# A change to a kernel

A Trainium2 kernel in raw Bass for eight cores. Each change is traced through the code before it is run; then its result is given, and at the end why.

## The inputs

From the reference program:

~~~python
D_MODEL = 1024
BATCH = 8
SEQ = 2048
DEPTH = 1
PLE_DIM = 256
POOL_WIDTH = D_MODEL // 2
POOL_GROUPS = 4
POOL_GROUP_DIM = POOL_WIDTH // POOL_GROUPS
POOL_WINDOWS = (2, 4, 8, 16)
SB_HEAD_DIM = 64
SB_HEADS = (D_MODEL // 2) // SB_HEAD_DIM
SB_WIDTH = SB_HEADS * SB_HEAD_DIM
Q_BLOCK = 128
N_BRANCHES = 2
OFF_Q = POOL_WIDTH
OFF_K = OFF_Q + SB_WIDTH
OFF_V = OFF_K + SB_WIDTH
OFF_GATE = OFF_V + SB_WIDTH
IN_WIDTH = OFF_GATE + N_BRANCHES * D_MODEL
N_GROUPS = 4
EXPERTS_PER_GROUP = 8
TOP_K_IN_GROUP = 2
D_EXPERT = D_MODEL // 2
LN_EPS = 1e-5
DEEPNORM_ALPHA = (2.0 * DEPTH) ** 0.25
DEEPNORM_BETA = (8.0 * DEPTH) ** -0.25
def setup_inputs(seed: int = 0) -> dict:
    key = jax.random.key(seed)
    ks = jax.random.split(key, 24)
    L, D = DEPTH, D_MODEL
    def nrm(k, shape, scale):
        return jax.random.normal(k, shape, jnp.float32) * scale
    col_scale = jnp.concatenate([
        jnp.ones((POOL_WIDTH + 2 * SB_WIDTH,), jnp.float32),
        jnp.full((SB_WIDTH,), DEEPNORM_BETA, jnp.float32),
        jnp.ones((N_BRANCHES * D,), jnp.float32)])
    return {
        "x": nrm(ks[0], (BATCH, SEQ, D), 1.0),
        "p": nrm(ks[1], (DEPTH, BATCH, SEQ, PLE_DIM), 1.0),
        "w_in": nrm(ks[2], (L, D, IN_WIDTH), D ** -0.5) * col_scale,
        "w_pool": nrm(ks[3], (L, POOL_GROUPS, POOL_GROUP_DIM, POOL_GROUP_DIM), POOL_GROUP_DIM ** -0.5),
        "pool_scale": 1.0 + nrm(ks[4], (L, POOL_WIDTH), 0.1),
        "w_pu": nrm(ks[5], (L, POOL_WIDTH, D), DEEPNORM_BETA * POOL_WIDTH ** -0.5),
        "w_au": nrm(ks[6], (L, SB_WIDTH, D), DEEPNORM_BETA * SB_WIDTH ** -0.5),
        "w_o": nrm(ks[7], (L, D, D), DEEPNORM_BETA * D ** -0.5),
        "ln1_g": 1.0 + nrm(ks[8], (L, D), 0.02),
        "ln1_b": nrm(ks[9], (L, D), 0.02),
        "w_rg": nrm(ks[10], (L, D, N_GROUPS), D ** -0.5),
        "b_rg": nrm(ks[11], (L, N_GROUPS), 0.01),
        "w_re": nrm(ks[12], (L, N_GROUPS, D, EXPERTS_PER_GROUP), D ** -0.5),
        "b_re": nrm(ks[13], (L, N_GROUPS, EXPERTS_PER_GROUP), 0.01),
        "w_eg": nrm(ks[14], (L, N_GROUPS, EXPERTS_PER_GROUP, D, D_EXPERT), DEEPNORM_BETA * D ** -0.5),
        "w_eu": nrm(ks[15], (L, N_GROUPS, EXPERTS_PER_GROUP, D, D_EXPERT), DEEPNORM_BETA * D ** -0.5),
        "w_ed": nrm(ks[16], (L, N_GROUPS, EXPERTS_PER_GROUP, D_EXPERT, D), DEEPNORM_BETA * D_EXPERT ** -0.5),
        "w_pg": nrm(ks[17], (L, D, D), D ** -0.5),
        "w_pp": nrm(ks[18], (L, PLE_DIM, D), DEEPNORM_BETA * PLE_DIM ** -0.5),
        "ln2_g": 1.0 + nrm(ks[19], (L, D), 0.02),
        "ln2_b": nrm(ks[20], (L, D), 0.02),
    }
~~~

## The kernel

This version passes the check below. Parts that the changes do not touch are left out, as marked.

~~~python
import numpy as np
from contextlib import ExitStack
import concourse.bass as bass
import concourse.mybir as mybir
from concourse.bass_utils import run_bass_kernel_spmd
F32 = mybir.dt.float32
BF16 = mybir.dt.bfloat16
AF = mybir.ActivationFunctionType
ALU = mybir.AluOpType
AX = mybir.AxisListType
S = 2048
D = 1024
NT = S // 128
ALPHA = 2.0 ** 0.25
EPS = 1e-5
NEXP = 32
WIN = (2, 4, 8, 16)
ARENA_KB = 207
CB = 144
HB = CB // 2
CO = 128
NTHR = -(-(S - CB) // CO)
NOV = max(min(n * NTHR, (2 * S - n * (CB - CO + 1)) // CO) for n in range(1, NEXP + 1))
NROW = NEXP * CB + NOV * CO
NSEQ = NEXP + NOV
assert NOV == NEXP - 1
U32 = mybir.dt.uint32
I32 = mybir.dt.int32
T_ONE = 12 + NTHR
T_K = T_ONE + 32
T_E = T_K + 32
T_J = T_E + 32
T_P = T_J + NOV
NTAB = T_P + 1
ZCOL = NROW * D // 128
ZCUT = [(a, min(4096, ZCOL - a)) for a in range(0, ZCOL, 4096)]
assert ZCOL % 1024 == 0
NZ = len(ZCUT) + -(-2 * NOV // 8)
def build():
    nc = bass.Bass("TRN2", target_bir_lowering=False)
    def din(name, shape):
        return nc.dram_tensor(name, list(shape), F32, kind="ExternalInput").ap()
# ... lines 43 to 64 left out
    xs_dram = nc.dram_tensor("xsorted", [NROW, D], BF16).ap()
    ys_dram = nc.dram_tensor("ysorted", [NROW, D], F32).ap()
    acc_dram = nc.dram_tensor("accum", [S, D], F32).ap()
    out_d = nc.dram_tensor("out", [S, D], F32, kind="ExternalOutput").ap()
    with ExitStack() as es:
        arena = es.enter_context(nc.sbuf_tensor("arena", [128, ARENA_KB * 256], F32))
        ps = es.enter_context(nc.psum_tensor("ps", [128, 4096], F32))
        def sem(name):
            return es.enter_context(nc.semaphore(name))
        def R(kb, nkb, dt=F32):
            a = arena[:, int(kb * 256):int((kb + nkb) * 256)]
            return a if dt == F32 else a.bitcast(dt)
        def bank(b, n=1):
            return ps[:, b * 512:(b + n) * 512]
        def k3(ap, k):
            return ap.rearrange("p (k n) -> p k n", k=k)
# ... lines 81 to 91 left out
        XT = k3(R(14, 32, BF16), 8)
        xs = [R(62, 4), R(66, 4)]
        PO = k3(R(46, 16, BF16), 4)
        AO = k3(R(62, 16, BF16), 4)
        QT = k3(R(78, 16, BF16), 4)
# ... lines 97 to 113 left out
        tabs = R(12.25, 0.75)[:, 0:NTAB]
        idbf = R(13, 0.25, BF16)
        zt = R(176, 2, BF16)
        MG = k3(R(78, 32, BF16), 8)
# ... lines 118 to 128 left out
        x1bs = [R(62 + 4 * j, 4) for j in range(3)]
        LOG = k3(R(74, 2.25), NT)
        wr_sb = k3(R(76.5, 1.125), 8)
        tb2 = [R(186, 2), R(188, 2)]
        bnst = [R(13.25, 0.0625)[:, 0:12], R(13.3125, 0.0625)[:, 0:12]]
        STT = k3(R(206, 0.5), NT)
        x1Tfs = [k3(R(190, 4), 8), k3(R(194, 4), 8)]
        XTt = [k3(R(198, 2, BF16), 8), k3(R(200, 2, BF16), 8)]
        sgb = [R(202, 2), R(204, 2)]
        RA, RB = R(46, 2), R(48, 2)
        MA, MB, MC = R(52, 1, BF16), R(53, 1, BF16), R(54, 1, BF16)
        RD, RE_ = R(55, 2), R(57, 2)
        RS = R(59, 3)
        w1g, w2g = R(206.5, 0.0625), R(206.5625, 0.0625)
        idx1, idx2 = R(206.625, 0.0625, U32), R(206.6875, 0.0625, U32)
        widx, oidx = R(206.75, 0.125, U32), R(206.875, 0.125, U32)
        def expert_slot(kb):
            return k3(R(kb, 8, BF16), 8), k3(R(kb + 8, 8, BF16), 8), k3(R(kb + 16, 8, BF16), 4)
        w_b = [expert_slot(110 + 24 * j) for j in range(3)]
        w_o = [expert_slot(78), expert_slot(14)]
        xt_b = [k3(R(46 + 4 * j, 4, BF16)[0:HB, :], 2) for j in range(3)]
        xt_o = [R(58, 2, BF16), R(60, 2, BF16)]
        XTs = [k3(R(62, 2.25, BF16), 8), k3(R(65, 2, BF16), 8)]
        hT = [k3(R(68, 1.125, BF16), 4), k3(R(69.5, 1, BF16), 4)]
        sgx = [[R(71 + 1.125 * d2, kb) for d2 in range(2)] for kb in (1.125, 1)]
        y_b = [k3(R(182 + 8 * j, 8)[0:HB, :], 2) for j in range(2)]
        y_o = [R(198 + 4 * j, 4) for j in range(2)]
        dg = [[R((38 if i < 8 else 102) + i % 8 + 0.5 * q, 0.5) for q in range(2)] for i in range(NT)]
        def xtp(rows):
            return [ps[:, j * 512:(j + 1) * 512].bitcast(BF16)[:, 0:4 * rows].rearrange("p (k n) -> p k n", k=4) for j in range(2)]
        accb = [R(158 + 4 * i, 4) if i < 6 else R(110 + 4 * (i - 6), 4) for i in range(NT)]
        ya = [R(14 + 4 * j, 4) for j in range(6)]
        yb = [R(78 + 4 * j, 4) for j in range(6)]
        ob = [R(46 + 4 * j, 4) for j in range(4)]
        bnst2 = [R(13.25, 0.0625)[:, 0:12], R(13.3125, 0.0625)[:, 0:12]]
        STT2 = k3(R(62, 0.5), NT)
        d_ident = sem("d_ident")
        d_cst = sem("d_cst")
        d_misc = sem("d_misc")
        d_xs = [sem("d_xs0"), sem("d_xs1")]
        s_cbf = sem("s_cbf")
        s_xtp = sem("s_xtp")
        s_xta = sem("s_xta")
# ... lines 172 to 208 left out
        d_xr = [sem("d_xr0"), sem("d_xr1")]
        d_acc = [sem("d_acc0"), sem("d_acc1"), sem("d_acc2")]
        s_y = sem("s_y")
        s_r = sem("s_r")
# ... lines 213 to 241 left out
        d_wd = [sem("d_wd%d" % j) for j in range(3)]
        d_xb = [sem("d_xb%d" % j) for j in range(3)]
        d_xo = [sem("d_xo%d" % j) for j in range(2)]
        d_og = [sem("d_og%d" % j) for j in range(2)]
        d_ou = [sem("d_ou%d" % j) for j in range(2)]
        d_od = [sem("d_od%d" % j) for j in range(2)]
        d_yb = [sem("d_yb%d" % j) for j in range(2)]
        d_yo = [sem("d_yo%d" % j) for j in range(2)]
        s_dg = sem("s_dg")
        s_tr = sem("s_tr")
        s_xta2 = sem("s_xta2")
        s_xtd2 = sem("s_xtd2")
        s_g = sem("s_g")
        s_u = sem("s_u")
        s_sg = sem("s_sg")
        s_h = sem("s_h")
# ... lines 258 to 275 left out
        EV = []
        ca = cd = turn = 0
        for n in range(80):
            if n < 32 and n % 8 >= 4:
                ca += 1
            elif n < 48:
                turn += 1
                if turn % 2:
                    cd += 1
                else:
                    ca += 1
            else:
                ca += 1
                cd += 1
            EV.append((ca, cd))
        NSTEP = [0, 1, 3, 6, 10]
        UN = [(h, hf, kb) for h in range(8) for hf in range(2) for kb in range(8 * hf + 7, -1, -1)]
        NU = len(UN)
        C0 = [max(kb * 128 - hf * 1024, 0) for (h, hf, kb) in UN]
        DIAG = [kb * 128 >= hf * 1024 for (h, hf, kb) in UN]
        FIRST = [kb == 8 * hf + 7 for (h, hf, kb) in UN]
        FILL = [c0 % 512 != 0 for c0 in C0]
# ... lines 298 to 301 left out
        def pieces(c0):
            return [(c0, 512), (512, 1024)] if c0 < 512 else [(c0, 1024)]
        def base(s):
            return s % 2 == 0
        def rows_of(s):
            return CB if base(s) else CO
        def chunks_of(s):
            return [(0, HB), (HB, CB)] if base(s) else [(0, CO)]
        nY = [s // 2 * 3 + s % 2 * 2 for s in range(NSEQ + 1)]
        nDN = [2 * n for n in nY]
        GATES = [(pair, cc, tc) for pair in range(2) for cc in range(4) for tc in range(4)]
        @block.sync
        def _(sp):
# ... lines 315 to 326 left out
            def win_block(dst, cb):
                return sp.dma_start(out=dst, in_=win_d[:, cb * 512:(cb + 1) * 512].rearrange("(k p) n -> p k n", p=128))
# ... lines 329 to 334 left out
            sp.wait_ge(s_zt, 1)
            zrows = xs_dram.rearrange("r d -> (r d)").rearrange("(p n) -> p n", p=128)
            for (a, w) in ZCUT:
                sp.dma_start(out=zrows[:, a:a + w].rearrange("p (r n) -> p r n", n=1024), in_=zt[:, 0:1024].unsqueeze(1).to_broadcast([128, w // 1024, 1024])).then_inc(d_z, 16)
            orows = ys_dram[NEXP * CB:NROW, :].rearrange("(p r) (h n) -> p (r h) n", p=128, h=2)
            for a in range(0, 2 * NOV, 8):
                w = min(8, 2 * NOV - a)
                sp.dma_start(out=orows[:, a:a + w, :], in_=zt.bitcast(F32).unsqueeze(1).to_broadcast([128, w, 512])).then_inc(d_z, 16)
            sp.dma_start(out=tabs, in_=tab_d).then_inc(d_tab, 16)
            sp.wait_ge(s_gp, len(GATES))
            sp.dma_start(out=wr_sb, in_=wr_d.rearrange("(k p) n -> p k n", p=128)).then_inc(d_wr, 16)
            for i in range(NT + 2):
                if i < NT:
                    if i >= 2:
                        sp.wait_ge(s_r, i - 1)
                    sp.dma_start(out=xr[i % 2], in_=x_d[i * 128:(i + 1) * 128, :]).then_inc(d_xr[i % 2], 16)
                if i >= 2:
                    t = i - 2
                    sp.wait_ge(s_acc, 2 * t + 2)
                    sp.dma_start(out=acc_dram[t * 128:(t + 1) * 128, :], in_=x1bs[t % 3]).then_inc(d_acc[t % 3], 16)
            sp.wait_ge(s_x1, NT)
            sp.dma_start(out=g_bc, in_=ln2g_d.partition_broadcast(128)).then_inc(d_ln2, 16)
            sp.dma_start(out=b_bc, in_=ln2b_d.partition_broadcast(128)).then_inc(d_ln2, 16)
            def load_rows(e):
                sp.dma_start(out=xt_b[e % 3], in_=xs_dram[e * CB:(e + 1) * CB, :].rearrange("(p q) n -> p q n", q=2)).then_inc(d_xb[e % 3], 16)
            sp.wait_ge(s_idx, 2)
            sp.wait_ge(d_sc, 16 * 2 * NT)
            for t in range(3):
                sp.wait_ge(d_acc[t], 16 * ((NT - t + 2) // 3))
            for e in range(3):
                load_rows(e)
            for e in range(NEXP):
                if e + 3 < NEXP:
                    sp.wait_ge(s_tr, 2 * e + 1)
                    load_rows(e + 3)
                sp.wait_ge(s_ya, nY[2 * e + 1])
                sp.wait_ge(s_yd, nY[2 * e + 1])
                sp.dma_start(out=ys_dram[e * CB:(e + 1) * CB, :].rearrange("(p q) n -> p q n", q=2), in_=y_b[e % 2]).then_inc(d_yb[e % 2], 16)
                if e >= NEXP - 3:
                    g = e - (NEXP - 3)
                    sp.wait_ge(s_dn, nDN[2 * e + 1])
                    for i in range(6 * g, min(6 * g + 6, NT)):
                        sp.dma_start(out=accb[i], in_=acc_dram[i * 128:(i + 1) * 128, :]).then_inc(d_al[g], 16)
            for i in range(NT):
                sp.wait_ge(n_b, i + 1)
                sp.dma_start(out=out_d[i * 128:(i + 1) * 128, :], in_=ob[i % 4]).then_inc(d_out[i % 4], 16)
            for j in range(4):
                sp.wait_ge(d_out[j], 16 * (NT // 4))
        @block.tensor
        def _(pe):
            pe.wait_ge(d_ident, 16)
            for i in range(NT):
                b = i % 2
                pe.wait_ge(d_xs[b], 16 * (i // 2 + 1))
                if i >= 2:
                    pe.wait_ge(s_xta, i - 1)
                    pe.wait_ge(s_xtd, i - 1)
                for k in range(8):
                    ins = pe.transpose(out=ps[:, b * 1024 + k * 128: b * 1024 + (k + 1) * 128], in_=xs[b][:, k * 128:(k + 1) * 128], identity=ident)
                ins.then_inc(s_xtp, 1)
            def free_bank(n):
                if n >= 8:
                    if EV[n - 8][0]:
                        pe.wait_ge(s_eva, EV[n - 8][0])
                    pe.wait_ge(s_evd, EV[n - 8][1])
            def proj(n, w, m, tc):
                free_bank(n)
                for k in range(8):
                    ins = pe.matmul(bank(n % 8), lhsT=w[:, k, m * 128:(m + 1) * 128], rhs=XT[:, k, tc * 512:(tc + 1) * 512], start=(k == 0), stop=(k == 7))
                ins.then_inc(s_grp, 1)
# ... lines 405 to 433 left out
            def scores(u):
                h, hf, kb = UN[u]
                if u >= 2:
                    pe.wait_ge(s_e, u - 1)
                for (a, b) in pieces(C0[u]):
                    ins = pe.matmul(Zb[u % 2][:, a:b], lhsT=NKTp[:, h, kb * 128:(kb + 1) * 128], rhs=QT[:, h // 2, hf * 1024 + a: hf * 1024 + b], start=True, stop=True)
                ins.then_inc(s_z, 1)
            def sums(u):
                h, hf, kb = UN[u]
                sp_u = SPb[u % 2]
                if DIAG[u]:
                    pe.wait_ge(s_spm, nDIAG[u + 1])
                else:
                    pe.wait_ge(s_sp, u + 1)
                if u >= 1:
# ... lines 449 to 457 left out
            def mix(u):
                h, hf, kb = UN[u]
                if DIAG[u]:
                    pe.wait_ge(s_am, nDIAG[u + 1])
                    if nFILL[u + 1]:
                        pe.wait_ge(s_a0, nFILL[u + 1])
                else:
                    pe.wait_ge(s_a, u + 1)
                if FIRST[u] and nFIRST[u]:
                    pe.wait_ge(s_ao, nFIRST[u])
                for j in range(C0[u] // 512, 2):
# ... lines 469 to 497 left out
            def out_proj(i):
                if i >= 1:
                    pe.wait_ge(s_r, i)
                for hh in range(2):
                    for k in range(8):
                        ins = pe.matmul(bank(hh), lhsT=MG[:, k, i * 128:(i + 1) * 128], rhs=wo_bf[:, k, hh * 512:(hh + 1) * 512], start=(k == 0), stop=(k == 7))
                ins.then_inc(s_y, 1)
            def flip(i):
                pe.wait_ge(s_x1, i + 1)
                if i >= 1:
                    pe.wait_ge(s_ta, 2 * i)
                    pe.wait_ge(s_td, 2 * i)
                for k in range(8):
                    ins = pe.transpose(out=ps[:, 1024 + k * 128: 1024 + (k + 1) * 128], in_=x1bs[i % 3][:, k * 128:(k + 1) * 128], identity=ident)
                ins.then_inc(s_t1, 1)
            def heads(i):
# ... lines 514 to 527 left out
                        pe.wait_ge(s_log, i + 1)
                    for k in range(8):
                        ins = pe.matmul(bank(4 + hh), lhsT=XTt[b][:, k, :], rhs=wpg_bf[:, k, hh * 512:(hh + 1) * 512], start=(k == 0), stop=(k == 7))
                    ins.then_inc(s_pg, 1)
                    if i >= 1:
                        pe.wait_ge(s_tb, 2 * i - hh)
                    for k in range(2):
                        ins = pe.matmul(bank(6 + hh), lhsT=pT[:, k, i * 128:(i + 1) * 128], rhs=wpp_bf[:, k, hh * 512:(hh + 1) * 512], start=(k == 0), stop=(k == 1))
                    ins.then_inc(s_pp, 1)
            for it in range(NT + 2):
                if it < NT:
                    out_proj(it)
                if it >= 2:
                    heads(it - 2)
                if 1 <= it <= NT:
                    flip(it - 1)
            pe.wait_ge(s_mask, 1)
            pe.matmul(bank(0), lhsT=mask01, rhs=MA, start=True, stop=False)
            pe.matmul(bank(0)[:, 32:512], lhsT=ones_bf, rhs=MB[:, 0:480], start=False, stop=True)
            pe.matmul(bank(1)[:, 0:32], lhsT=ones_bf, rhs=MB[:, 480:512], start=True, stop=True).then_inc(s_rank, 1)
            def rows_T(s):
                n = s // 2
                if base(s):
                    pe.wait_ge(d_xb[n % 3], 16 * (n // 3 + 1))
                else:
                    pe.wait_ge(d_xo[n % 2], 16 * (n // 2 + 1))
                if s >= 1:
                    pe.wait_ge(s_xta2, s)
                    pe.wait_ge(s_xtd2, s)
                tp = xtp(rows_of(s))
                for k in range(8):
                    for q, (a, b) in enumerate(chunks_of(s)):
                        rows = xt_b[n % 3][:, q, :] if base(s) else xt_o[n % 2]
                        ins = pe.transpose(out=tp[k // 4][:, k % 4, a:b], in_=rows[:, k * 128:(k + 1) * 128], identity=idbf[0:b - a, 0:b - a])
                ins.then_inc(s_tr, 1)
            def gate_up(s):
                n, rows = s // 2, rows_of(s)
                pe.wait_ge(s_xta2, s + 1)
                pe.wait_ge(s_xtd2, s + 1)
                wg, wu, wd = w_b[n % 3] if base(s) else w_o[n % 2]
                for d2 in range(2):
                    if base(s):
                        pe.wait_ge(d_wg[n % 3], 16 * (n // 3 + 1))
                    else:
                        pe.wait_ge(d_og[n % 2], 16 * (n // 2 + 1))
                    if s >= 1:
                        pe.wait_ge(s_sg, 2 * s + d2 - 1)
                    for c in range(2):
                        for k in range(8):
                            ins = pe.matmul(bank(2 + d2)[:, c * rows:(c + 1) * rows], lhsT=wg[:, k, (2 * d2 + c) * 128:(2 * d2 + c + 1) * 128], rhs=XTs[s % 2][:, k, :], start=(k == 0), stop=(k == 7))
                    ins.then_inc(s_g, 1)
                    if base(s):
                        pe.wait_ge(d_wu[n % 3], 16 * (n // 3 + 1))
                    else:
                        pe.wait_ge(d_ou[n % 2], 16 * (n // 2 + 1))
                    if s >= 1:
                        pe.wait_ge(s_h, 2 * s + d2 - 1)
                    for c in range(2):
                        for k in range(8):
                            ins = pe.matmul(bank(4 + d2)[:, c * rows:(c + 1) * rows], lhsT=wu[:, k, (2 * d2 + c) * 128:(2 * d2 + c + 1) * 128], rhs=XTs[s % 2][:, k, :], start=(k == 0), stop=(k == 7))
                    ins.then_inc(s_u, 1)
            def down(s):
                n = s // 2
                pe.wait_ge(s_h, 2 * s + 2)
                if base(s):
                    pe.wait_ge(d_wd[n % 3], 16 * (n // 3 + 1))
                else:
                    pe.wait_ge(d_od[n % 2], 16 * (n // 2 + 1))
                wd = (w_b[n % 3] if base(s) else w_o[n % 2])[2]
                for m, (a, b) in enumerate(chunks_of(s)):
                    for hh in range(2):
                        if nY[s] + m:
                            pe.wait_ge(s_yd if hh else s_ya, nY[s] + m)
                        for dc in range(4):
                            ins = pe.matmul(bank(6 + hh)[0:b - a, :], lhsT=hT[s % 2][:, dc, a:b], rhs=wd[:, dc, hh * 512:(hh + 1) * 512], start=(dc == 0), stop=(dc == 3))
                        ins.then_inc(s_dn, 1)
            pe.wait_ge(s_idx, 1)
            rows_T(0)
            for s in range(NSEQ + 1):
                if s + 1 < NSEQ:
                    rows_T(s + 1)
                if s < NSEQ:
                    gate_up(s)
                if s >= 1:
                    down(s - 1)
            pe.wait_ge(s_dg, 2 * NT)
            for i in range(NT):
                b = i % 6
                pe.wait_ge(d_al[i // 6], 16 * min(6, NT - i // 6 * 6))
                if i == 0:
                    pe.wait_ge(s_ya, nY[NSEQ])
                    pe.wait_ge(s_yd, nY[NSEQ])
                if i >= 4:
                    pe.wait_ge(n_nrm, i - 3)
                pe.wait_ge(d_ga[b], 16 * (i // 6 + 1))
                pe.wait_ge(d_gb[b], 16 * (i // 6 + 1))
                for hh in range(2):
                    to = bank(i % 4 * 2 + hh)
                    half = slice(hh * 512, (hh + 1) * 512)
                    pe.matmul(to, lhsT=ident, rhs=accb[i][:, half], start=True, stop=False)
                    pe.matmul(to, lhsT=dg[i][0], rhs=ya[b][:, half], start=False, stop=False)
# ... lines 629 to 631 left out
        def _(act):
            for i in range(NT):
                act.wait_ge(s_xtp, i + 1)
                act.copy(out=XT[:, 0:4, i * 128:(i + 1) * 128], in_=k3(bank(2 * (i % 2)), 4)).then_inc(s_xta, 1)
            act.wait_ge(d_misc, 64)
            turn = 0
            for g in range(4):
                for tc in range(4):
                    turn += 1
                    if turn % 2 == 0:
                        act.wait_ge(s_grp, 8 * g + tc + 1)
                        if g:
                            act.wait_ge(s_pooled, g)
                            act.wait_ge(s_edge, NSTEP[g])
                        act.copy(out=up[:, tc * 512:(tc + 1) * 512], in_=bank((8 * g + tc) % 8)).then_inc(s_eva, 1)
                for tc in range(4):
                    n = 8 * g + 4 + tc
                    act.wait_ge(s_grp, n + 1)
                    act.activation(out=PO[:, g, tc * 512:(tc + 1) * 512], in_=bank(n % 8), func=AF.Identity, scale=pscale[:, g:g + 1]).then_inc(s_eva, 1)
            for n in range(32, 48):
                turn += 1
                if turn % 2 == 0:
                    m, tc = (n - 32) // 4, n % 4
                    act.wait_ge(s_grp, n + 1)
                    act.copy(out=QT[:, m, tc * 512:(tc + 1) * 512], in_=bank(n % 8)).then_inc(s_eva, 1)
            act.wait_ge(s_zk, 1)
            for n in range(48, 64):
# ... lines 659 to 662 left out
            for i in range(NT):
                n = 64 + i
                act.wait_ge(s_grp, n + 1)
                act.copy(out=Vp[:, i, :, 0, 0:64], in_=bank(n % 8).rearrange("p (m r d) -> p m r d", m=4, r=2)[:, :, 0, :]).then_inc(s_eva, 1)
            def soft(u):
                c0 = C0[u]
                zb = u % 2
                act.wait_ge(s_z, u + 1)
                act.activation(out=Eb[zb][:, c0:], in_=Zb[zb][:, c0:], func=AF.Exp, scale=-1.0).then_inc(s_e, 1)
                if u >= 2:
                    act.wait_ge(s_pb, u - 1)
                    act.wait_ge(s_s, nADD[u - 1])
                act.wait_ge(s_e, u + 1)
                act.activation(out=SPb[zb][:, c0:], in_=Eb[zb][:, c0:], func=AF.Ln, bias=1.0).then_inc(s_sp, 1)
            def weights(u):
                c0 = C0[u]
                zb = u % 2
                act.wait_ge(s_pb, u + 1)
                if u >= 2:
                    act.wait_ge(s_o, u - 1)
                act.activation(out=Ab[zb][:, c0:], in_=PBp[:, c0:], func=AF.Exp, scale=-1.0).then_inc(s_a, 1)
# ... lines 684 to 696 left out
            for it in range(NT + 2):
                if 1 <= it <= NT:
                    i = it - 1
                    act.wait_ge(s_x1, i + 1)
                    act.copy(out=X1B[:, i, :], in_=x1bs[i % 3]).then_inc(s_xb, 1)
                if it < NT:
                    i = it
                    st = STT[:, i, :]
                    act.wait_ge(s_nb, i + 1)
                    if i >= 3:
                        act.wait_ge(d_acc[i % 3], 16 * (i // 3))
                    act.activation(out=x1bs[i % 3], in_=rbufs[i % 2], func=AF.Identity, scale=st[:, 2:3], bias=st[:, 3:4]).then_inc(s_nrm, 1)
                if it >= 2:
                    i = it - 2
                    for hh in (1, 0):
                        act.wait_ge(s_pg, 2 * i + 2 - hh)
                        if i >= 1:
                            act.wait_ge(s_tb, 2 * i - hh)
                        act.activation(out=sgb[hh], in_=bank(4 + hh), func=AF.Sigmoid).then_inc(s_sgb, 1)
                if 1 <= it <= NT:
                    i = it - 1
                    act.wait_ge(s_t1, i + 1)
                    if i >= 2:
                        act.wait_ge(s_pg, 2 * (i - 1))
                    act.copy(out=XTt[i % 2][:, 0:4, :], in_=k3(bank(2), 4)).then_inc(s_ta, 1)
                    act.wait_ge(s_td, 2 * i + 1)
                    act.copy(out=XTt[i % 2][:, 4:8, :], in_=k3(bank(3), 4)).then_inc(s_ta, 1)
            act.wait_ge(s_ex, 1)
            act.activation(out=RS[:, 64:128], in_=RS[:, 64:128], func=AF.Exp).then_inc(s_exa, 1)
            act.wait_ge(s_ex, 2)
            act.activation(out=RS[:, 32:48], in_=RS[:, 32:48], func=AF.Exp).then_inc(s_exa, 1)
            def rows_a(s):
                act.wait_ge(s_tr, s + 1)
                if s >= 2:
                    act.wait_ge(s_u, 2 * (s - 1))
                act.copy(out=XTs[s % 2][:, 0:4, :], in_=xtp(rows_of(s))[0]).then_inc(s_xta2, 1)
            def silu(s):
                for d2 in range(2):
                    act.wait_ge(s_g, 2 * s + d2 + 1)
                    if s >= 1:
                        act.wait_ge(s_h, 2 * s + d2 - 1)
                    act.activation(out=sgx[s % 2][d2], in_=bank(2 + d2)[:, 0:2 * rows_of(s)], func=AF.Silu).then_inc(s_sg, 1)
            def out_a(s):
                n = s // 2
                if n >= 2:
                    act.wait_ge((d_yb if base(s) else d_yo)[n % 2], 16 * (n // 2))
                for m, (a, b) in enumerate(chunks_of(s)):
                    act.wait_ge(s_dn, nDN[s] + 2 * m + 1)
                    act.copy(out=y_b[n % 2][:, m, 0:512] if base(s) else y_o[n % 2][:, 0:512], in_=bank(6)[0:b - a, :]).then_inc(s_ya, 1)
            rows_a(0)
            for s in range(NSEQ + 1):
                if s + 1 < NSEQ:
                    rows_a(s + 1)
                if s < NSEQ:
                    silu(s)
                if s >= 1:
                    out_a(s - 1)
            for it in range(NT + 1):
                if it < NT:
                    st = STT2[:, it, :]
                    act.wait_ge(n_mv, it + 1)
                    act.activation(out=st[:, 4:5], in_=st[:, 1:2], func=AF.Sqrt, bias=EPS).then_inc(n_sd, 1)
                if it >= 1:
                    i = it - 1
                    st = STT2[:, i, :]
                    act.wait_ge(n_nb, i + 1)
                    if i >= 4:
                        act.wait_ge(d_out[i % 4], 16 * (i // 4))
                    act.activation(out=ob[i % 4], in_=ps[:, i % 4 * 1024:i % 4 * 1024 + 1024], func=AF.Identity, scale=st[:, 2:3], bias=st[:, 3:4]).then_inc(n_nrm, 1)
        @block.vector
        def _(dve):
            for i in range(NT):
                dve.wait_ge(s_xtp, i + 1)
# ... lines 770 to 819 left out
            for u in range(NU):
                h, hf, kb = UN[u]
                c0 = C0[u]
                if kb > 0:
                    if FIRST[u]:
                        dve.wait_ge(s_s0, nFIRST[u + 1])
                    else:
                        dve.wait_ge(s_s, nADD[u])
                    if DIAG[u]:
                        dve.wait_ge(s_spm, nDIAG[u + 1])
                    else:
                        dve.wait_ge(s_sp, u + 1)
                    dve.wait_ge(s_pb, u + 1)
                    dve.tensor_tensor(out=Sb[:, c0:], in0=Sb[:, c0:], in1=SPb[u % 2][:, c0:], op=ALU.add).then_inc(s_s, 1)
                else:
                    pb = (h % 2) * 64
                    dve.wait_ge(s_o, u + 1)
# ... lines 837 to 849 left out
                def then(ins):
                    nonlocal n
                    n += 1
                    ins.then_inc(rstd, 1)
                    dve.wait_ge(rstd, n)
# ... lines 855 to 904 left out
            T = NT
            nq = [0]
            def chain(ins):
                ins.then_inc(s_q, 1)
                nq[0] += 1
                dve.wait_ge(s_q, nq[0])
            def bc(a2, n):
                return a2.unsqueeze(2).to_broadcast([128, T, n])
            def tabrow(o, n, t=T):
                return tabs[:, o:o + n].unsqueeze(1).to_broadcast([128, t, n])
# ... lines 915 to 919 left out
            def first_of(mask, n, o):
                chain(dve.tensor_tensor(out=mask, in0=mask, in1=tabrow(o, n), op=ALU.mult))
                chain(dve.reduce_max(out=gm, in_=mask, axis=AX.X))
                chain(dve.tensor_tensor(out=mask, in0=mask, in1=bc(gm, n), op=ALU.is_equal))
            def four(ap):
                return ap.rearrange("p (t g e) -> p t g e", t=T, g=4)
            def by_group(m8):
                return m8.unsqueeze(2).to_broadcast([128, T, 4, 8])
# ... lines 928 to 948 left out
            for sh in (1, 2, 4, 8):
                w = 32 * sh
                dve.tensor_copy(out=dst[:, 0:w], in_=src[:, 0:w])
                chain(dve.tensor_tensor(out=dst[:, w:512], in0=src[:, w:512], in1=src[:, 0:512 - w], op=ALU.add))
                src, dst = dst, (MC if dst is MB else MB)
            chain(dve.tensor_copy(out=MB, in_=MC))
            dve.tensor_copy(out=MA[:, 0:2], in_=MA[:, 0:2]).then_inc(s_mask, 1)
# ... lines 956 to 971 left out
            chain(dve.tensor_tensor(out=df, in0=ovi, in1=ov, op=ALU.subtract))
            chain(dve.scalar_tensor_tensor(out=df, in0=df, scalar=float(CO), in1=tabs[:, T_K:T_K + 32], op0=ALU.mult, op1=ALU.add))
            rk = bank(0)
            chain(dve.scalar_tensor_tensor(out=RB.rearrange("p (t e) -> p t e", t=T), in0=rk.rearrange("p (t e) -> p t e", t=T), scalar=float(CB),
                                           in1=df.unsqueeze(1).to_broadcast([128, T, 32]), op0=ALU.is_ge, op1=ALU.mult))
            chain(dve.tensor_tensor(out=RB, in0=RB, in1=rk, op=ALU.add))
            chain(dve.tensor_tensor(out=RB.rearrange("p (t e) -> p t e", t=T), in0=RB.rearrange("p (t e) -> p t e", t=T), in1=tabrow(T_E, 32), op=ALU.add))
            chain(dve.tensor_tensor(out=four(RA), in0=four(RB), in1=gm4, op=ALU.mult))
            chain(dve.tensor_tensor(out=four(RD), in0=four(RA), in1=by_group(mk1), op=ALU.mult))
            chain(dve.reduce_sum(out=gm, in_=RD.rearrange("p (t e) -> p t e", t=T), axis=AX.X))
            chain(dve.tensor_tensor(out=four(RE_), in0=four(RA), in1=by_group(mk2), op=ALU.mult))
            chain(dve.reduce_sum(out=m1, in_=RE_.rearrange("p (t e) -> p t e", t=T), axis=AX.X))
            chain(dve.tensor_copy(out=idx1, in_=gm))
            chain(dve.tensor_copy(out=idx2, in_=m1))
            dve.tensor_copy(out=RS[:, 0:1], in_=RS[:, 0:1]).then_inc(s_idx, 1)
            half = (NOV + 1) // 2
            for a in range(0, NOV, half):
                n = min(half, NOV - a)
                c3 = RA[:, 0:n * 32].rearrange("p (j e) -> p j e", e=32)
                chain(dve.tensor_tensor(out=c3, in0=ovi.unsqueeze(1).to_broadcast([128, n, 32]), in1=tabs[:, T_J + a:T_J + a + n].unsqueeze(2).to_broadcast([128, n, 32]), op=ALU.is_le))
                chain(dve.reduce_sum(out=RB[:, a:a + n], in_=c3, axis=AX.X))
            chain(dve.tensor_scalar(out=RB[:, 0:NOV], in0=RB[:, 0:NOV], scalar1=128.0, scalar2=tabs[:, T_P:T_P + 1], op0=ALU.mult, op1=ALU.add))
            chain(dve.tensor_copy(out=widx[:, 0:NOV], in_=RB[:, 0:NOV]))
            tj = tabs[:, T_J:T_J + NOV]
            chain(dve.tensor_scalar(out=RB[:, 0:NOV], in0=tj, scalar1=ovi[:, 31:32], scalar2=float(2 * NROW), op0=ALU.is_ge, op1=ALU.mult))
            chain(dve.scalar_tensor_tensor(out=RB[:, 0:NOV], in0=tj, scalar=float(CO), in1=RB[:, 0:NOV], op0=ALU.mult, op1=ALU.add))
            dve.tensor_scalar(out=oidx[:, 0:NOV], in0=RB[:, 0:NOV], scalar1=tabs[:, T_P:T_P + 1], scalar2=float(NEXP * CB), op0=ALU.add, op1=ALU.add).then_inc(s_idx, 1)
            def rows_d(s):
                dve.wait_ge(s_tr, s + 1)
                if s >= 2:
                    dve.wait_ge(s_u, 2 * (s - 1))
                dve.tensor_copy(out=XTs[s % 2][:, 4:8, :], in_=xtp(rows_of(s))[1]).then_inc(s_xtd2, 1)
            def act_mul(s):
                if s >= 2:
                    dve.wait_ge(s_dn, nDN[s - 1])
                for d2 in range(2):
                    dve.wait_ge(s_u, 2 * s + d2 + 1)
                    dve.wait_ge(s_sg, 2 * s + d2 + 1)
                    dve.tensor_tensor(out=hT[s % 2][:, 2 * d2:2 * d2 + 2, :], in0=k3(bank(4 + d2)[:, 0:2 * rows_of(s)], 2), in1=k3(sgx[s % 2][d2], 2), op=ALU.mult).then_inc(s_h, 1)
            def out_d2(s):
                n = s // 2
                if n >= 2:
                    dve.wait_ge((d_yb if base(s) else d_yo)[n % 2], 16 * (n // 2))
                for m, (a, b) in enumerate(chunks_of(s)):
                    dve.wait_ge(s_dn, nDN[s] + 2 * m + 2)
                    dve.tensor_copy(out=y_b[n % 2][:, m, 512:1024] if base(s) else y_o[n % 2][:, 512:1024], in_=bank(7)[0:b - a, :]).then_inc(s_yd, 1)
            rows_d(0)
            for s in range(NSEQ + 1):
                if s + 1 < NSEQ:
                    rows_d(s + 1)
                if s < NSEQ:
                    act_mul(s)
                if s >= 1:
                    out_d2(s - 1)
            dve.wait_ge(d_ln2, 32)
            for it in range(NT + 2):
                if it < NT:
                    st, bn = STT2[:, it, :], bnst2[it % 2]
                    dve.wait_ge(n_sum, it + 1)
                    dve.bn_stats(out=bn[:, 0:6], in_=bank(it % 4 * 2)).then_inc(n_bn, 1)
                    dve.bn_stats(out=bn[:, 6:12], in_=bank(it % 4 * 2 + 1)).then_inc(n_bn, 1)
                    dve.wait_ge(n_bn, 2 * it + 2)
                    dve.bn_aggr(out=st[:, 0:2], in_=bn).then_inc(n_mv, 1)
                if 1 <= it <= NT:
                    st = STT2[:, it - 1, :]
                    dve.wait_ge(n_sd, it)
                    dve.reciprocal(out=st[:, 2:3], in_=st[:, 4:5]).then_inc(n_rstd, 1)
                    dve.wait_ge(n_rstd, it)
                    dve.scalar_tensor_tensor(out=st[:, 3:4], in0=st[:, 0:1], scalar=-1.0, in1=st[:, 2:3], op0=ALU.mult, op1=ALU.mult).then_inc(n_nb, 1)
                if it >= 2:
# ... lines 1042 to 1047 left out
        def _(pool):
            pool.wait_ge(d_cst, 16)
            pool.tensor_copy(out=cbf_flat, in_=cstf[:, 0:384]).then_inc(s_cbf, 1)
            pool.wait_ge(d_ident, 16)
            pool.tensor_copy(out=idbf, in_=ident).then_inc(s_cbf, 1)
            pool.wait_ge(d_wpool, 16)
            pool.tensor_copy(out=wpool_bf, in_=wpool_st).then_inc(s_wpool, 1)
# ... lines 1055 to 1082 left out
            def fill(u):
                if FIRST[u]:
                    if u:
                        pool.wait_ge(s_pb, u)
                        pool.wait_ge(s_s, nADD[u])
                    pool.memset(Sb, 0.0).then_inc(s_s0, 1)
                if FILL[u]:
                    if u >= 2:
                        pool.wait_ge(s_o, u - 1)
                    c0 = C0[u]
                    pool.memset(Ab[u % 2][:, c0 // 512 * 512:c0], 0.0).then_inc(s_a0, 1)
            def mask_sp(u):
                if DIAG[u]:
                    c0 = C0[u]
                    pool.wait_ge(s_sp, u + 1)
                    pool.tensor_tensor(out=SPb[u % 2][:, c0:c0 + 128], in0=SPb[u % 2][:, c0:c0 + 128], in1=mask01, op=ALU.mult).then_inc(s_spm, 1)
            def mask_a(u):
                if DIAG[u]:
                    c0 = C0[u]
                    pool.wait_ge(s_a, u + 1)
                    pool.tensor_tensor(out=Ab[u % 2][:, c0:c0 + 128], in0=Ab[u % 2][:, c0:c0 + 128], in1=mask01, op=ALU.mult).then_inc(s_am, 1)
# ... lines 1104 to 1114 left out
            def gate_block(slot, cb):
                return pool.dma_start(out=gw[slot], in_=win_d[:, cb * 512:(cb + 1) * 512].rearrange("(k p) n -> p k n", p=128))
# ... lines 1117 to 1133 left out
            def flat(w):
                return w.rearrange("p k n -> p (k n)")
            def load_gate(e):
                pool.dma_start(out=flat(w_b[e % 3][0]), in_=weg_d[e * 128:(e + 1) * 128, :]).then_inc(d_wg[e % 3], 16)
            def load_up(e):
                pool.dma_start(out=flat(w_b[e % 3][1]), in_=weu_d[e * 128:(e + 1) * 128, :]).then_inc(d_wu[e % 3], 16)
            def load_down(e):
                pool.dma_start(out=flat(w_b[e % 3][2]), in_=wed_d[e * 128:(e + 1) * 128, :]).then_inc(d_wd[e % 3], 16)
            def fetch(o, m, w_d, arrived):
                pool.indirect_dma_start(out=flat(w_o[o % 2][m]), out_offset=None, in_=w_d, in_offset=bass.IndirectOffsetOnAxis(ap=widx[:, o:o + 1], axis=0),
                                        bounds_check=last_w, oob_is_err=False).then_inc(arrived[o % 2], 16)
            def fetch_rows(o):
                pool.indirect_dma_start(out=xt_o[o % 2], out_offset=None, in_=xs_dram, in_offset=bass.IndirectOffsetOnAxis(ap=oidx[:, o:o + 1], axis=0),
                                        bounds_check=last_r, oob_is_err=False).then_inc(d_xo[o % 2], 16)
            pool.wait_ge(d_misc, 64)
            for i in range(NT):
# ... lines 1150 to 1168 left out
            for i in range(NT):
                for idx in (idx1, idx2):
                    pool.indirect_dma_start(out=xs_dram, out_offset=bass.IndirectOffsetOnAxis(ap=idx[:, i:i + 1], axis=0), in_=X1B[:, i, :], in_offset=None).then_inc(d_sc, 16)
            pool.wait_ge(s_idx, 2)
            fetch(0, 0, weg_d, d_og)
# ... lines 1174 to 1181 left out
            for i in range(NT):
                for q, w in enumerate((w1g, w2g)):
                    pool.tensor_scalar(out=dg[i][q], in0=ident, scalar1=w[:, i:i + 1], scalar2=None, op0=ALU.mult).then_inc(s_dg, 1)
            for s in range(NSEQ):
                n = s // 2
                pool.wait_ge(s_u, 2 * s + 2)
                if base(s):
                    if n + 3 < NEXP:
                        load_gate(n + 3)
                        load_up(n + 3)
                        pool.wait_ge(s_dn, nDN[s + 1])
                        load_down(n + 3)
                else:
                    if n + 2 < NOV:
                        fetch_rows(n + 2)
                        fetch(n + 2, 0, weg_d, d_og)
# ... lines 1198 to 1201 left out
                    pool.wait_ge(s_yd, nY[s + 1])
                    pool.indirect_dma_start(out=ys_dram, out_offset=bass.IndirectOffsetOnAxis(ap=oidx[:, n:n + 1], axis=0), in_=y_o[n % 2], in_offset=None,
                                            bounds_check=last_r, oob_is_err=False).then_inc(d_yo[n % 2], 16)
            for j in range(2):
                pool.wait_ge(d_yb[j], 16 * ((NEXP - j + 1) // 2))
                pool.wait_ge(d_yo[j], 16 * ((NOV - j + 1) // 2))
            for i in range(NT):
                b = i % 6
                if i >= 6:
                    pool.wait_ge(n_sum, i - 5)
                pool.indirect_dma_start(out=ya[b], out_offset=None, in_=ys_dram, in_offset=bass.IndirectOffsetOnAxis(ap=idx1[:, i:i + 1], axis=0)).then_inc(d_ga[b], 16)
                pool.indirect_dma_start(out=yb[b], out_offset=None, in_=ys_dram, in_offset=bass.IndirectOffsetOnAxis(ap=idx2[:, i:i + 1], axis=0)).then_inc(d_gb[b], 16)
    return nc
def make_tables():
    e = np.arange(32)
    row = np.concatenate([np.arange(4, 0, -1), np.arange(8, 0, -1), CB + CO * np.arange(NTHR), np.ones(32),
                          (NEXP - 1) * CB - CB * e, CB * e, np.arange(NOV)]).astype(np.float32)
    return np.concatenate([np.broadcast_to(row, (128, row.size)), np.arange(128, dtype=np.float32)[:, None]], axis=1).astype(np.float32)
def make_consts():
    j = np.arange(128)
    triU = (j[:, None] >= j[None, :]).astype(np.float32)
    ones = np.ones((128, 128), np.float32)
    mask01 = (j[:, None] < j[None, :]).astype(np.float32)
    rcs = np.zeros((4, 16), np.float32)
    for g, w in enumerate(WIN):
        rcs[g] = 1.0 / np.minimum(np.arange(1, 17), w)
    rcs = np.broadcast_to(rcs.reshape(1, 64), (128, 64))
    return np.ascontiguousarray(np.concatenate([triU, ones, mask01, rcs], axis=1).astype(np.float32))
# ... lines 1230 to 1261 left out
~~~

## The check

Each version is built for the chip and then run in the instruction-level simulator with its race detector on. The run must end, and the outputs must be finite and agree with the reference within bounds. A version can fail by a data race, a semaphore race, a deadlock, NaN or inf, wrong values, a read of memory that it has not written, or a refusal by the build. The simulator fills memory that was never written with NaN and refuses most reads of bytes that still belong to an earlier tile.

## Change 1, to the kernel above

~~~diff
--- before.py
+++ after.py
@@ -146,9 +146,9 @@
             return k3(R(kb, 8, BF16), 8), k3(R(kb + 8, 8, BF16), 8), k3(R(kb + 16, 8, BF16), 4)
         w_b = [expert_slot(110 + 24 * j) for j in range(3)]
         w_o = [expert_slot(78), expert_slot(14)]
-        xt_b = [k3(R(46 + 4 * j, 4, BF16)[0:HB, :], 2) for j in range(3)]
         xt_o = [R(58, 2, BF16), R(60, 2, BF16)]
-        XTs = [k3(R(62, 2.25, BF16), 8), k3(R(65, 2, BF16), 8)]
+        XT_b = [k3(R(46 + 4 * j, 2.25, BF16), 8) for j in range(3)]
+        XT_o = k3(R(65, 2, BF16), 8)
         hT = [k3(R(68, 1.125, BF16), 4), k3(R(69.5, 1, BF16), 4)]
         sgx = [[R(71 + 1.125 * d2, kb) for d2 in range(2)] for kb in (1.125, 1)]
         y_b = [k3(R(182 + 8 * j, 8)[0:HB, :], 2) for j in range(2)]
@@ -356,7 +356,7 @@
             sp.dma_start(out=g_bc, in_=ln2g_d.partition_broadcast(128)).then_inc(d_ln2, 16)
             sp.dma_start(out=b_bc, in_=ln2b_d.partition_broadcast(128)).then_inc(d_ln2, 16)
             def load_rows(e):
-                sp.dma_start(out=xt_b[e % 3], in_=xs_dram[e * CB:(e + 1) * CB, :].rearrange("(p q) n -> p q n", q=2)).then_inc(d_xb[e % 3], 16)
+                sp.dma_start_transpose(out=XT_b[e % 3], in_=xs_dram[e * CB:(e + 1) * CB, :]).then_inc(d_xb[e % 3], 16)
             sp.wait_ge(s_idx, 2)
             sp.wait_ge(d_sc, 16 * 2 * NT)
             for t in range(3):
@@ -365,11 +365,11 @@
                 load_rows(e)
             for e in range(NEXP):
                 if e + 3 < NEXP:
-                    sp.wait_ge(s_tr, 2 * e + 1)
+                    sp.wait_ge(s_u, 4 * e + 2)
                     load_rows(e + 3)
                 sp.wait_ge(s_ya, nY[2 * e + 1])
                 sp.wait_ge(s_yd, nY[2 * e + 1])
-                sp.dma_start(out=ys_dram[e * CB:(e + 1) * CB, :].rearrange("(p q) n -> p q n", q=2), in_=y_b[e % 2]).then_inc(d_yb[e % 2], 16)
+                sp.dma_start(out=ys_dram[e * CB:(e + 1) * CB, :].rearrange("(q p) n -> p q n", q=2), in_=y_b[e % 2]).then_inc(d_yb[e % 2], 16)
                 if e >= NEXP - 3:
                     g = e - (NEXP - 3)
                     sp.wait_ge(s_dn, nDN[2 * e + 1])
@@ -545,25 +545,23 @@
             pe.matmul(bank(0), lhsT=mask01, rhs=MA, start=True, stop=False)
             pe.matmul(bank(0)[:, 32:512], lhsT=ones_bf, rhs=MB[:, 0:480], start=False, stop=True)
             pe.matmul(bank(1)[:, 0:32], lhsT=ones_bf, rhs=MB[:, 480:512], start=True, stop=True).then_inc(s_rank, 1)
-            def rows_T(s):
-                n = s // 2
-                if base(s):
-                    pe.wait_ge(d_xb[n % 3], 16 * (n // 3 + 1))
-                else:
-                    pe.wait_ge(d_xo[n % 2], 16 * (n // 2 + 1))
-                if s >= 1:
-                    pe.wait_ge(s_xta2, s)
-                    pe.wait_ge(s_xtd2, s)
-                tp = xtp(rows_of(s))
+            def rows_T(o):
+                pe.wait_ge(d_xo[o % 2], 16 * (o // 2 + 1))
+                if o >= 1:
+                    pe.wait_ge(s_xta2, o)
+                    pe.wait_ge(s_xtd2, o)
                 for k in range(8):
-                    for q, (a, b) in enumerate(chunks_of(s)):
-                        rows = xt_b[n % 3][:, q, :] if base(s) else xt_o[n % 2]
-                        ins = pe.transpose(out=tp[k // 4][:, k % 4, a:b], in_=rows[:, k * 128:(k + 1) * 128], identity=idbf[0:b - a, 0:b - a])
+                    ins = pe.transpose(out=xtp(CO)[k // 4][:, k % 4, :], in_=xt_o[o % 2][:, k * 128:(k + 1) * 128], identity=idbf)
                 ins.then_inc(s_tr, 1)
             def gate_up(s):
                 n, rows = s // 2, rows_of(s)
-                pe.wait_ge(s_xta2, s + 1)
-                pe.wait_ge(s_xtd2, s + 1)
+                if base(s):
+                    pe.wait_ge(d_xb[n % 3], 16 * (n // 3 + 1))
+                    xT = XT_b[n % 3]
+                else:
+                    pe.wait_ge(s_xta2, n + 1)
+                    pe.wait_ge(s_xtd2, n + 1)
+                    xT = XT_o
                 wg, wu, wd = w_b[n % 3] if base(s) else w_o[n % 2]
                 for d2 in range(2):
                     if base(s):
@@ -574,7 +572,7 @@
                         pe.wait_ge(s_sg, 2 * s + d2 - 1)
                     for c in range(2):
                         for k in range(8):
-                            ins = pe.matmul(bank(2 + d2)[:, c * rows:(c + 1) * rows], lhsT=wg[:, k, (2 * d2 + c) * 128:(2 * d2 + c + 1) * 128], rhs=XTs[s % 2][:, k, :], start=(k == 0), stop=(k == 7))
+                            ins = pe.matmul(bank(2 + d2)[:, c * rows:(c + 1) * rows], lhsT=wg[:, k, (2 * d2 + c) * 128:(2 * d2 + c + 1) * 128], rhs=xT[:, k, :], start=(k == 0), stop=(k == 7))
                     ins.then_inc(s_g, 1)
                     if base(s):
                         pe.wait_ge(d_wu[n % 3], 16 * (n // 3 + 1))
@@ -584,7 +582,7 @@
                         pe.wait_ge(s_h, 2 * s + d2 - 1)
                     for c in range(2):
                         for k in range(8):
-                            ins = pe.matmul(bank(4 + d2)[:, c * rows:(c + 1) * rows], lhsT=wu[:, k, (2 * d2 + c) * 128:(2 * d2 + c + 1) * 128], rhs=XTs[s % 2][:, k, :], start=(k == 0), stop=(k == 7))
+                            ins = pe.matmul(bank(4 + d2)[:, c * rows:(c + 1) * rows], lhsT=wu[:, k, (2 * d2 + c) * 128:(2 * d2 + c + 1) * 128], rhs=xT[:, k, :], start=(k == 0), stop=(k == 7))
                     ins.then_inc(s_u, 1)
             def down(s):
                 n = s // 2
@@ -602,10 +600,9 @@
                             ins = pe.matmul(bank(6 + hh)[0:b - a, :], lhsT=hT[s % 2][:, dc, a:b], rhs=wd[:, dc, hh * 512:(hh + 1) * 512], start=(dc == 0), stop=(dc == 3))
                         ins.then_inc(s_dn, 1)
             pe.wait_ge(s_idx, 1)
-            rows_T(0)
             for s in range(NSEQ + 1):
-                if s + 1 < NSEQ:
-                    rows_T(s + 1)
+                if base(s) and s // 2 < NOV:
+                    rows_T(s // 2)
                 if s < NSEQ:
                     gate_up(s)
                 if s >= 1:
@@ -725,11 +722,11 @@
             act.activation(out=RS[:, 64:128], in_=RS[:, 64:128], func=AF.Exp).then_inc(s_exa, 1)
             act.wait_ge(s_ex, 2)
             act.activation(out=RS[:, 32:48], in_=RS[:, 32:48], func=AF.Exp).then_inc(s_exa, 1)
-            def rows_a(s):
-                act.wait_ge(s_tr, s + 1)
-                if s >= 2:
-                    act.wait_ge(s_u, 2 * (s - 1))
-                act.copy(out=XTs[s % 2][:, 0:4, :], in_=xtp(rows_of(s))[0]).then_inc(s_xta2, 1)
+            def rows_a(o):
+                act.wait_ge(s_tr, o + 1)
+                if o >= 1:
+                    act.wait_ge(s_u, 4 * o)
+                act.copy(out=XT_o[:, 0:4, :], in_=xtp(CO)[0]).then_inc(s_xta2, 1)
             def silu(s):
                 for d2 in range(2):
                     act.wait_ge(s_g, 2 * s + d2 + 1)
@@ -743,10 +740,9 @@
                 for m, (a, b) in enumerate(chunks_of(s)):
                     act.wait_ge(s_dn, nDN[s] + 2 * m + 1)
                     act.copy(out=y_b[n % 2][:, m, 0:512] if base(s) else y_o[n % 2][:, 0:512], in_=bank(6)[0:b - a, :]).then_inc(s_ya, 1)
-            rows_a(0)
             for s in range(NSEQ + 1):
-                if s + 1 < NSEQ:
-                    rows_a(s + 1)
+                if base(s) and s // 2 < NOV:
+                    rows_a(s // 2)
                 if s < NSEQ:
                     silu(s)
                 if s >= 1:
@@ -996,11 +992,11 @@
             chain(dve.tensor_scalar(out=RB[:, 0:NOV], in0=tj, scalar1=ovi[:, 31:32], scalar2=float(2 * NROW), op0=ALU.is_ge, op1=ALU.mult))
             chain(dve.scalar_tensor_tensor(out=RB[:, 0:NOV], in0=tj, scalar=float(CO), in1=RB[:, 0:NOV], op0=ALU.mult, op1=ALU.add))
             dve.tensor_scalar(out=oidx[:, 0:NOV], in0=RB[:, 0:NOV], scalar1=tabs[:, T_P:T_P + 1], scalar2=float(NEXP * CB), op0=ALU.add, op1=ALU.add).then_inc(s_idx, 1)
-            def rows_d(s):
-                dve.wait_ge(s_tr, s + 1)
-                if s >= 2:
-                    dve.wait_ge(s_u, 2 * (s - 1))
-                dve.tensor_copy(out=XTs[s % 2][:, 4:8, :], in_=xtp(rows_of(s))[1]).then_inc(s_xtd2, 1)
+            def rows_d(o):
+                dve.wait_ge(s_tr, o + 1)
+                if o >= 1:
+                    dve.wait_ge(s_u, 4 * o)
+                dve.tensor_copy(out=XT_o[:, 4:8, :], in_=xtp(CO)[1]).then_inc(s_xtd2, 1)
             def act_mul(s):
                 if s >= 2:
                     dve.wait_ge(s_dn, nDN[s - 1])
@@ -1015,10 +1011,9 @@
                 for m, (a, b) in enumerate(chunks_of(s)):
                     dve.wait_ge(s_dn, nDN[s] + 2 * m + 2)
                     dve.tensor_copy(out=y_b[n % 2][:, m, 512:1024] if base(s) else y_o[n % 2][:, 512:1024], in_=bank(7)[0:b - a, :]).then_inc(s_yd, 1)
-            rows_d(0)
             for s in range(NSEQ + 1):
-                if s + 1 < NSEQ:
-                    rows_d(s + 1)
+                if base(s) and s // 2 < NOV:
+                    rows_d(s // 2)
                 if s < NSEQ:
                     act_mul(s)
                 if s >= 1:
~~~

### Trace

1. The hunks in order.
 - Buffers: `xt_b` (three, 72 partitions, 4 KiB each) and the pair `XTs` (62 and 65 KiB) go. `XT_b` arrives at 46, 50 and 54 KiB, [128, 8, 144] bf16, and `XT_o` at 65 KiB, [128, 8, 128].
 - SP: `load_rows` becomes `dma_start_transpose`, its reuse wait becomes `s_u >= 4e+2`, and the `ys_dram` store changes from `(p q)` to `(q p)`.
 - PE: `rows_T(o)` handles overflow steps only (banks 0 and 1, `d_xo`, `s_xta2`, `s_xtd2`, `s_tr`). `gate_up` waits on `d_xb` for base steps, and the matmuls read `xT`.
 - PE, ACT and DVE loops: the prologue call goes, and `rows_*(s // 2)` runs at even s while s//2 < 31.
 - ACT and DVE: `rows_a(o)` and `rows_d(o)` write `XT_o`, with reuse wait `s_u >= 4*o`.

2. Is the transpose operand legal? It is issued from SP, which is HWDGE. Its dtype is 2-byte, its destination is SBUF, and there is no accumulate. The source is 144 x 1024, and 144 = 9*16. The destinations start at 46, 50 and 54 KiB, and each k row is 288 bytes = 9*32. The Trainium skill's DMA page asks for a 2-byte dtype, a partition dim in multiples of 16 and 32-byte alignment, and these hold. All such transposes come from one issuer, SP, and the printed gathers do not transpose, so the warning about two transposing streams is not met. The printed code has no remote writes either. How the builder splits the 3-D output is not shown; nothing printed refuses it.

3. Do values keep their rows? `XT_b[p,k,r]` should hold source row r, column 128k+p, which matches the weight rows indexed by k and p. `down` uses chunks (0,72) and (72,144), so `y_b[p,q]` holds row 72q+p. The store `"(q p) n -> p q n"` with q=2 sends it to row 72q+p. The former interleaving 2p+q is replaced on both sides, so the values agree.

4. Is `XT_b` overwritten too early? For e=0, `load_rows(3)` waits `s_u >= 2`, which is both halves of step 0. For e=10 the wait is 42, which is after step 20. For e=28 it is 114, after step 56. Each gate matmul precedes the counted up matmul on PE, and PE completes matmuls in program order. The slot is free when rewritten. `d_xb[n%3]` is waited at 16*(n//3+1), and the next load of a slot is issued only after its previous consumer has waited.

5. Do the first loads hit live routing data? `XT_b[0]` covers 46-48.25 (`RA`, `RB`), `XT_b[1]` covers 50-52.25 (`MA`), and `XT_b[2]` covers 54-56.25 (`MC`, `RD`). SP waits `s_idx >= 2`, and the last DVE instruction, the `oidx` one, raises it after reading `RB`. The printed routing ops are chained and the PE's rank matmuls precede `s_idx`. These close.

6. Overflow counts.
 - o=0: PE issues `rows_T(0)`, then `gate_up(0)`. ACT and DVE wait `s_tr >= 1` and raise `s_xta2` and `s_xtd2` to 1. `gate_up(1)` needs 1.
 - o=15, at s=30: `rows_T(15)` needs 15. The copies need `s_u >= 60`, which is steps 0 through 29, so `gate_up(29)`, the last reader of `XT_o`, is done. `gate_up(31)` needs 16.
 - o=30, at s=60: the copies need 120, and `gate_up(61)` needs 31. At s=62, s//2=31 is not below 31, so nothing is called.
 - A refetch into `xt_o[n%2]` follows `s_u >= 4n+4`, which follows `rows_T(n)` on PE. Fetch o is issued during Pool step 2o-3, which needs `down(2o-3)`, issued by PE at s=2o-2, ahead of `rows_T(o)` at s=2o. There is no cycle.

7. PSUM: the transposes use banks 0 and 1. The `rk` read of bank 0 is chained before the first `s_idx`, which PE waits for. Later the combine writes banks 0 and 1 after `gate_up(61)` has waited for both final copies. There is no bank overlap.

8. What did `XT_o` bytes 65-67 KiB hold before? `x1bs` sits at 62-66, 66-70 and 70-74. So `XT_o[:, 0:4, :]` (65-66) lies in the last KiB of `x1bs[0]`, and `XT_o[:, 4:8, :]` (66-67) lies in the first KiB of `x1bs[1]`. The late readers are SP's stores `sp.dma_start(out=acc_dram[...], in_=x1bs[t % 3])`: tile 15 reads slot 0 and tile 13 reads slot 1. Is their completion ordered before the first copies into `XT_o`?

9. ACT waits inside its tile loop on `d_acc[i % 3]` at `16 * (i // 3)`. For i=15 that is 80, the five stores of tiles 0, 3, 6, 9 and 12; tile 15 would make it 96. For i=13 it is 64, tiles 1, 4, 7 and 10; tile 13 would make it 80. So ACT's own waits do not cover either final store. The printed DVE lines have no `d_acc` wait.

10. The only printed waits for the final values are SP's `sp.wait_ge(d_acc[t], 16 * ((NT - t + 2) // 3))`, that is 96, 80 and 80, just before the first `load_rows`. In the old code `rows_T(0)` waited `d_xb[0]`, raised by that load, and only then raised `s_tr`. Thus `s_tr >= 1` carried the `d_acc` completions to both copying engines.

11. Now `rows_T(0)` waits `s_idx >= 1` and `d_xo[0] >= 16`. The latter comes from Pool's `fetch_rows(0)`, which is issued independently of SP's `load_rows`. PE reaches the new `d_xb` wait only in `gate_up(0)`, after it has raised `s_tr`. ACT's `act.copy(out=XT_o[:, 0:4, :], ...)` at o=0 has no `s_u` wait and starts on `s_tr >= 1`.

12. Could Pool supply the order? Its first `fetch_rows` call falls in left-out lines (1174 to 1181), so a `d_acc` wait there cannot be excluded outright. The fetch needs scatter completion and `s_idx`; `d_sc` covers reads of `X1B`, a different buffer, and says nothing of the stores from `x1bs`. Could `s_idx` imply it? Routing follows the logits and runs on DVE; its printed lines have no wait on a store. Could SP queue order help? The store is only issued after `s_acc`, and the Trainium skill says completion is known only from the full semaphore increment, with no order between queues.

13. Are other writes over `x1bs` exposed? `hT` (68-70.5) and `sgx` (from 71) are written after `s_u` or `s_g` of `gate_up(0)`, which follows `d_xb[0]`, hence `d_acc`. Those stay covered. `STT2` at 62 comes at the end. Only the first `XT_o` copies lost the order.

14. Weighing: the transpose load, the row order, slot reuse and counts hold, with some doubt over how the builder lowers the 3-D transpose. The fault first met is ACT's (and DVE's) first write of `XT_o` against SP's reads of `x1bs[0]` (tile 15) and `x1bs[1]` (tile 13). The removed `d_xb` wait before `s_tr` was the path that ordered them, and no printed line replaces it. In time the stores may well finish during the routing, so finite values may be right; the race detector is expected to report the unordered pair. The forecast is a data race, short of certain because Pool's lines are partly unseen.

Verdict before the run: it fails with a data race (chance of passing: 27 in 100).

### Result

The version failed with a data race.

~~~text
RaceCondition: Single-core race (core 0)
WRITE(arena) without proper synchronization with prior op READ(arena) that updates d_acc0 to 96, but this WRITE only waited on d_acc0 >= 80. The prior op is SDMA packets on HWDGE queue of SP (qSPDynamicHW) engines 0,1,2,3,4,5,6,7,8,9,10,11,12,13,14,15 (#85 on engine 0).
Prior Instruction I-180 :  SP DMACopy out=[dt.float32@accum_set+1966080:[[1024, 128], [1, 1024]]] in=[dt.float32@arena_set+15872:[[52992, 128], [1, 1024]]] queue=qSPDynamicHW mode=Copy oob_is_err=True cce_op=AluOpType.bypass single_packet=False ant_dge_precooked=True  update:S[d_acc0]+=16
Current Instruction I-14237 : ACT TensorCopy out=[dt.bfloat16@arena_set+33280:[[105984, 128], [1, 512]]] in=[dt.bfloat16@ps_set:[[8192, 128], [1, 512]]]  update:S[s_xta2]++1
~~~

## Trying a fix

Steps 8 to 11 found it. The arena READ is tile 15's store from `x1bs[0]` (15872/256 = 62 KiB, `d_acc0` 96). The WRITE is ACT's first `XT_o` copy (33280/512 = 65 KiB, covered to 80). PE must again take `d_xb[0]` before `s_tr`, which covers DVE too.

~~~diff
--- before.py
+++ after.py
@@ -601,4 +601,5 @@
                         ins.then_inc(s_dn, 1)
             pe.wait_ge(s_idx, 1)
+            pe.wait_ge(d_xb[0], 16)
             for s in range(NSEQ + 1):
                 if base(s) and s // 2 < NOV:
~~~

SP issues `load_rows(0)` only after `d_acc` reaches 96, 80 and 80, so `s_tr >= 1` again carries all three to ACT and DVE. The load depends on nothing from `rows_T`, and its next increment on `d_xb[0]` follows `s_u >= 2`, so neither a deadlock nor a semaphore race should arise. Left is the 3-D layout of `dma_start_transpose`, whose values were never compared, and unprinted Pool lines. That keeps the chance well short of certain. Chance of passing: 76 in 100.

The patched version passed the check.

The run confirms that `d_xb[0]` taken before `s_tr` orders both first copies; the patched version was not run on a chip. It cures the fault. "PE must again take `d_xb[0]`" is too strong: full `d_acc` waits in both copiers would also do. It gives up the overlap of overflow step 0's transposes and first copies with `load_rows(0)`, a load that `gate_up(0)`, next on PE, waits for anyway.

## Why change 1 failed

The deciding rule is from the Trainium skill's DMA page: only the full semaphore increment shows that a DMA's data has landed. Before the change, PE's `d_xb[0]` wait in `rows_T(0)` protected both copiers, because SP issued that load after its full `d_acc` waits. DVE's pair with tile 13's store is likely, not named. On a chip the stores could therefore put overwritten rows into `accum`; not run.

The trace in hindsight. Steps 8 to 11 reached the cause and step 14 named the reported pair. Step 6's "which needs `down(2o-3)`" holds for the whole Pool step, through its later wait on `s_yd`, but it is more than the fetch itself needs: the printed `fetch_rows(n + 2)` follows `s_u >= 2 * s + 2`, which at s=2o-3 is 4o-4, so it needs `gate_up(2o-3)`. The printed wait on `s_dn` belongs to base steps, up to `down(2o-4)`. The absence of a cycle stands. Step 5's "printed routing ops are chained" is too broad: `dve.tensor_copy(out=dst[:, 0:w], in_=src[:, 0:w])` carries no semaphore.

Step 12's "The fetch needs scatter completion" rests on left-out Pool lines. The message settles that they gave ACT no covering wait. The patched version's pass settles, for the simulator, step 2's doubt about the 3-D transpose output.

To carry over. When a load's wait moves from a producer to a later consumer, list what that wait ordered besides its own data. For each buffer placed over earlier bytes, check that its first writer is still ordered after the full semaphore count of every DMA that reads them.
